# A change to a kernel

A Trainium2 kernel in raw Bass. Each change is traced through the code before it is run; then its result is given, and at the end why.

## The inputs

From the reference program:

~~~python
D_MODEL = 1024
BATCH = 1
SEQ = 1024
DEPTH = 1
ATT_HEADS = 8
ATT_HEAD_DIM = 64
ATT_WIDTH = ATT_HEADS * ATT_HEAD_DIM
Q_BLOCK = 128
FORGET_BIAS_CENTER = 2.0
GM_GROUPS = 4
GM_GROUP_DIM = 128
GM_WIDTH = GM_GROUPS * GM_GROUP_DIM
GM_CHUNK = 128
PEER_HEADS = 8
PEER_KEY_DIM = 256
PEER_HALF = PEER_KEY_DIM // 2
N_KEYS = 128
N_EXPERTS = N_KEYS * N_KEYS
PEER_TOPK = 16
PEER_TOK_BLOCK = 128
IN_COLS = 3 * ATT_WIDTH + ATT_HEADS + 2 * GM_WIDTH + 2 * D_MODEL
SPLIT_POINTS = (ATT_WIDTH, 2 * ATT_WIDTH, 3 * ATT_WIDTH, 3 * ATT_WIDTH + ATT_HEADS,
                3 * ATT_WIDTH + ATT_HEADS + 2 * GM_WIDTH,
                3 * ATT_WIDTH + ATT_HEADS + 2 * GM_WIDTH + D_MODEL)
EPS = 1e-6
kernel_name = "fox_gmlp_peer_adaln_hybrid"
_drawn_inputs = setup_inputs
def setup_inputs(seed: int = 0) -> dict:
    key = jax.random.key(seed)
    ks = jax.random.split(key, 20)
    nrm = jax.random.normal
    L, D = DEPTH, D_MODEL
    return {
        "x": nrm(ks[0], (BATCH, SEQ, D), jnp.float32),
        "c": nrm(ks[1], (BATCH, D), jnp.float32),
        "w_mod": nrm(ks[2], (L, D, 6 * D), jnp.float32) * (0.5 * D ** -0.5),
        "b_mod": nrm(ks[3], (L, 6 * D), jnp.float32) * 0.02,
        "norm1_g": 1.0 + 0.05 * nrm(ks[4], (L, D), jnp.float32),
        "w_in": nrm(ks[5], (L, D, IN_COLS), jnp.float32) * D ** -0.5,
        "b_forget": FORGET_BIAS_CENTER + 0.5 * nrm(ks[6], (L, ATT_HEADS), jnp.float32),
        "ln_v_g": 1.0 + 0.05 * nrm(ks[7], (L, GM_WIDTH), jnp.float32),
        "w_spatial": nrm(ks[8], (L, GM_GROUPS, GM_CHUNK, GM_CHUNK), jnp.float32) * GM_CHUNK ** -0.5,
        "b_spatial": 1.0 + 0.1 * nrm(ks[9], (L, GM_GROUPS, GM_CHUNK), jnp.float32),
        "w_branch_a": nrm(ks[10], (L, ATT_WIDTH, D), jnp.float32) * ATT_WIDTH ** -0.5,
        "w_branch_b": nrm(ks[11], (L, GM_WIDTH, D), jnp.float32) * GM_WIDTH ** -0.5,
        "w_out": nrm(ks[12], (L, D, D), jnp.float32) * D ** -0.5,
        "norm2_g": 1.0 + 0.05 * nrm(ks[13], (L, D), jnp.float32),
        "w_query": nrm(ks[14], (L, D, PEER_HEADS * PEER_KEY_DIM), jnp.float32) * D ** -0.5,
        "sub_keys": nrm(ks[15], (L, PEER_HEADS, 2, N_KEYS, PEER_HALF), jnp.float32) * PEER_HALF ** -0.5,
        "expert_u": nrm(ks[16], (L, N_EXPERTS, D), jnp.float32) * D ** -0.5,
        "expert_v": nrm(ks[17], (L, N_EXPERTS, D), jnp.float32) * PEER_HEADS ** -0.5,
        "final_g": 1.0 + 0.05 * nrm(ks[18], (D,), jnp.float32),
    }
def setup_inputs(seed=0):
    import zlib
    import numpy as np
    out = dict(_drawn_inputs(seed))
    spreads = {}
    factors = {'b_mod': 3.358,
     'norm1_g': 4.522,
     'b_forget': 2.716,
     'ln_v_g': 8.0,
     'b_spatial': 4.318,
     'norm2_g': 14.066}
    for name, (base, spread) in spreads.items():
        noise = np.random.default_rng([zlib.crc32(name.encode()), seed]).standard_normal(out[name].shape)
        drawn = base * np.exp(spread * noise) if base else spread * noise
        out[name] = __import__('jax').numpy.asarray(drawn.astype(out[name].dtype))
    for name, factor in factors.items():
        out[name] = (out[name] * factor).astype(out[name].dtype)
    return out
~~~

## The kernel

This version passes the check below. Parts that the changes do not touch are left out, as marked.

~~~python
from contextlib import ExitStack
import concourse.bass as bass
from concourse import mybir
F32 = mybir.dt.float32
F32R = mybir.dt.float32r
BF16 = mybir.dt.bfloat16
F16 = mybir.dt.float16
U32 = mybir.dt.uint32
ALU = mybir.AluOpType
ACT = mybir.ActivationFunctionType
AX = mybir.AxisListType
P = 128
D = 1024
SEQ = 1024
KD = D // P
TT = SEQ // P
HALF = 512
NH, DH = 8, 64
AW = NH * DH
GG, GD = 4, 128
GW = GG * GD
PH, TOPK, NKEYS = 8, 16, 128
PHALF = 128
NEXP = NKEYS * NKEYS
EPS = 1e-6
CW = 256
# ... lines 27 to 31 left out
DENSE = SEQ - GATHERED * P
HD = DENSE // 2
# ... lines 34 to 41 left out
        self.nc, self.ctx, self.kept = nc, ctx, KEEP
        self.early, self.early_sems = ExitStack(), []
        self.second, self.second_sems = ExitStack(), []
        self.psum = ctx.enter_context(nc.psum_tensor("psum", [P, 8, HALF], F32))
        self.bank = [self.psum[:, n, :] for n in range(8)]
    def sem(self, name, lasting=False):
        stack, sems = {False: (self.early, self.early_sems), RETRIEVE: (self.second, self.second_sems)}.get(lasting, (None, None))
        s = (stack or self.ctx).enter_context(self.nc.semaphore(name))
        if stack:
            sems.append(s)
        return s
# ... lines 53 to 74 left out
    def at(self, name, kb, shape, dt=F32):
        return self.nc.alloc_sbuf_tensor_at(name, shape, dt, offset=BASE + int(kb * KB))
# ... lines 77 to 86 left out
        self.hi = core.at(name + "_hi", kb_hi, shape, F32R)
        self.lo = core.at(name + "_lo", kb_lo, shape, F32R)
class Part:
    def __init__(self, halves, at):
        self.hi, self.lo = halves.hi[:, at], halves.lo[:, at]
# ... lines 92 to 94 left out
    def __init__(self, core, tag, raw, hi, lo, cw=CW, free=4, lasting=False):
# ... lines 96 to 103 left out
    def load(self, sp, s, i, parts, ahead=False):
# ... lines 105 to 124 left out
    def channels_unit(self, nc, pe, bank, s, nb, x, half, unit, kbs=range(KD), xk=0):
# ... lines 126 to 141 left out
    cols = slice(first * KD, end * KD)
# ... lines 143 to 151 left out
        self.squares = core.at(f"{tag}_squares", kb_squares, [P, D])
        self.tmp = [core.at(f"{tag}_tmp{k}", kb_tmp + 2 * k, [P, HALF]) for k in range(4)]
        self.ss, self.root, self.rstd = (core.at(f"{tag}_s{k}", kb_sums + k / 8, [P, TT]) for k in range(3))
# ... lines 155 to 164 left out
        at = slice(half * TT // 2, (half + 1) * TT // 2)
        nc.scalar.activation(self.root[:, at], self.ss[:, at], ACT.Sqrt).then_inc(self.root_done, 1)
    def invert(self, nc, dve, half):
        at = slice(half * TT // 2, (half + 1) * TT // 2)
# ... lines 169 to 185 left out
        self.nc, self.core, self.t, self.ring, self.sk, self.w_query, self.sub_keys, self.h = nc, core, t, ring, sk, w_query, sub_keys, h
        self.sk_t = core.at("rt_sk_t", 144, [P, 2 * PH, NKEYS])
        self.sk_in, self.sk_turned, self.sc_copied = (core.sem(f"rt_{n}", RETRIEVE) for n in ("sk_in", "sk_turned", "sc_copied"))
    def sync(self, sp):
        self.ring.load(sp, 0, 0, [(0, self.w_query[0, :, 0:CW])], ahead=True)
        for n in range(2):
            sp.dma_start(self.sk[:, n * PH:(n + 1) * PH, :], self.sub_keys[0, n * PH // 2:(n + 1) * PH // 2].rearrange(
                "h p k d -> k (h p) d")).then_inc(self.sk_in, 16)
# ... lines 194 to 222 left out
        self.nc, self.core, self.t, self.begin = nc, core, t, begin
# ... lines 224 to 229 left out
        self.first = Halves(core, "mg_first", 112, 116, [P, 4, CW])
# ... lines 231 to 236 left out
        self.g1, self.scaled, self.squares = (core.at(f"ro_{n}", 84 + 4 * k, [P, D]) for k, n in enumerate(("g1", "scaled", "squares")))
        self.tmp = [core.at(f"ro_tmp{k}", 184 + 4 * k, [P, KD, P]) for k in range(2)]
        self.ss, self.root, self.rstd = (core.at(f"ro_s{k}", 192 + k / 8, [P, TT]) for k in range(3))
# ... lines 240 to 242 left out
        self.units = [(0, b, half, side) for side in (1, 0) for b in range(2) for half in (1, 0)] + [
            (c, b, half, side) for c in range(1, self.NC) for b in range(2) for half in range(2) for side in range(2)]
# ... lines 245 to 248 left out
        self.x2_done, self.squared, self.averaged, self.rooted, self.xn_done, self.turned, self.affine, self.halved = (
            core.sem(f"ro_{n}") for n in ("x2_done", "squared", "averaged", "rooted", "xn_done", "turned", "affine", "halved"))
# ... lines 251 to 256 left out
        cols = slice(c * CW, (c + 1) * CW)
# ... lines 258 to 275 left out
        at = self.out_columns(c) * CW
# ... lines 277 to 384 left out
    def weigh(self, dve, n):
        nc = self.nc
        c, b, half, side = self.units[n]
        to, k = slice(half * HALF, (half + 1) * HALF), 2 * half
        own, other = (4, 2 * b + half) if c == 0 else (k, k + 1)
        dve.wait_ge(self.products, n + 1)
        dve.wait_ge(self.gate_open, 2 * c + b + 1)
        if n == 2:
            dve.wait_ge(self.attended, self.ATTENDED)
        nc.vector.tensor_tensor(self.part[other if side else own][:], self.core.bank[self.bank(n)], self.gate[b][:, side, to],
                                ALU.mult).then_inc(self.evicted, 1)
        if side == (c > 0):
            dve.drain()
            nc.vector.tensor_tensor(self.part[own][:], self.part[own][:], self.part[other][:], ALU.add)
            dve.drain()
            split(nc, self.m.hi[:, 2 * c + b, to], self.m.lo[:, 2 * c + b, to], self.part[own][:]).then_inc(self.gate_used, 1)
            if c == 0:
                dve.drain()
# ... lines 403 to 443 left out
        c, b, half, side = self.units[n]
# ... lines 445 to 454 left out
        ops = [(a[:, k0 + k, b * P:(b + 1) * P], v[k]) for a, v in ((w.lo, hi), (w.hi, lo), (w.hi, hi)) for k in range(4)]
        return [(n, m, len(ops), out, lhsT, rhs) for m, (lhsT, rhs) in enumerate(ops)]
    def merge(self, pe, ops):
        for n, m, end, out, lhsT, rhs in ops:
# ... lines 459 to 518 left out
def front(nc, core, t, x, c_in, b_mod, norm1_g, norm2_g, ln_v_g, b_forget, norm, ring, ring_g, w_in, w_mod, w_spatial, b_spatial,
# ... lines 520 to 527 left out
    root, rstd = core.at("gm_root", 194.375, [P, TT]), core.at("gm_rstd", 194.5, [P, TT])
# ... lines 529 to 547 left out
    stored, qk_hi = core.sems("pj_stored", 4, True), core.sem("pj_qk_hi")
# ... lines 549 to 553 left out
    multiplied, summed, gates_ready, gates_turned, rows_ready = (
        core.sem(f"gm_{n}") for n in ("multiplied", "summed", "gates_ready", "gates_turned", "rows_ready"))
    groups = [("u", COL_U, 2, 4), ("gv", COL_GV, 2, TT), ("f", COL_F, 1, 2), ("v", COL_V, 2, TT), ("qk", 0, 4, 4)]
    slots = [(kind, col + CW * c, c, per) for kind, col, n, per in groups for c in range(n)]
    first = [sum(slot[3] for slot in slots[:n]) for n in range(len(slots) + 1)]
    at_slot = {kind: [n for n, slot in enumerate(slots) if slot[0] == kind][-1] for kind, _, _, _ in groups}
    GV, F, V, LAST = at_slot["gv"], at_slot["f"], at_slot["v"], len(slots) - 1
# ... lines 561 to 575 left out
    mx, neg, total, inv = (core.keep(f"at_s{n}", [P, 4]) for n in range(4))
    q_in, k_in, decay_in = core.sems("at_q_in", 2), core.sems("at_k_in", 2), core.sems("at_decay_in", 2)
    scored, logits, shifted, exped, scaled, turned_p, weight_raised, weight_lowered, weighed, folded = (
        core.sem(f"at_{n}") for n in ("scored", "logits", "shifted", "exped", "scaled", "turned", "weight_raised",
                                      "weight_lowered", "weighed", "folded"))
# ... lines 581 to 583 left out
    AHEAD_GATES = 2
# ... lines 585 to 596 left out
        half = 1 - n // 4
        return n % 4, slice(half * HALF, (half + 1) * HALF)
    units = [(g, half) for g in range(GG) for half in range(2)]
    def free_at(n):
        return first[n - 1] + ring.FREE if n else 0
    with nc.Block() as block:
# ... lines 603 to 1196 left out
        def _(act):
# ... lines 1198 to 1215 left out
            def affine(n):
# ... lines 1217 to 1219 left out
                if n >= 4:
                    act.wait_ge(norm.halved, n - 3)
                    nc.scalar.activation(h.hi[:, k, half * HALF:(half + 1) * HALF], src, ACT.Identity, bias=t.b1[:, k:k + 1],
                                         scale=t.a1[:, k:k + 1])
                nc.scalar.activation(norm.tmp[n % 4][:], src, ACT.Identity, bias=t.b1[:, k:k + 1],
                                     scale=t.a1[:, k:k + 1]).then_inc(norm.affine, 1)
# ... lines 1226 to 1251 left out
            for n, (kind, col, c, per) in enumerate(slots):
# ... lines 1253 to 1257 left out
                for j in range(per):
# ... lines 1259 to 1268 left out
                    elif kind == "f":
                        ins = nc.scalar.activation(z[0:NH, j * HALF:(j + 1) * HALF], bank[0:NH, :], ACT.Identity,
                                                   bias=t.b_forget[0:NH, 0:1])
# ... lines 1272 to 1295 left out
            def exp(u):
# ... lines 1297 to 1299 left out
                nc.scalar.activation(prob[u % 4][:, 0:n], prob[u % 4][:, 0:n], ACT.Exp, bias=neg[:, u % 4:u % 4 + 1],
                                     scale=DH ** -0.5, accum_out=total[:, u % 4:u % 4 + 1]).then_inc(exped, 1)
# ... lines 1302 to 1395 left out
class Ahead:
# ... lines 1397 to 1402 left out
        self.nc, self.core, self.t, self.h = nc, core, t, h
# ... lines 1404 to 1406 left out
        self.un_in, self.stored = core.sems("ah_un_in", 2, True), core.sems("ah_stored", 2, True)
# ... lines 1408 to 1411 left out
        at = self.core.at
# ... lines 1413 to 1419 left out
        at = self.core.at
# ... lines 1421 to 1428 left out
    def load_columns(self, sp, n, m):
        sp.wait_ge(self.hidden, n * 2 + 2)
        step, e = divmod(self.block(n), 2)
# ... lines 1432 to 1439 left out
    def load(self, sp, n, m):
# ... lines 1441 to 1463 left out
    def hide(self, pe, n, m, half):
# ... lines 1465 to 1469 left out
        to = slice(half * HD, (half + 1) * HD)
        ops = [(a[:, k, :], b[:, k, to]) for a, b in ((self.ut_lo[m], self.h.hi), (self.ut_hi[m], self.h.lo), (self.ut_hi[m], self.h.hi))
# ... lines 1472 to 1475 left out
    def upper(self, act, n, m):
        for q in range(2):
            act.wait_ge(self.turned, (n - self.HEADS) * 2 + (q + 5))
            act.wait_ge(self.hidden, n * 2 + 2)
            self.nc.scalar.activation(self.ut(self.ut_hi, m, q), self.turn_bank[q].rearrange("p (k n) -> p k n", k=4),
                                      ACT.Copy).then_inc(self.hi_out, 1)
    def lower(self, act, n, m):
        for q in range(2):
            act.wait_ge(self.left, (n - self.HEADS) * 2 + (q + 1))
            self.nc.scalar.activation(self.ut(self.ut_lo, m, q), self.turn_bank[q].rearrange("p (k n) -> p k n", k=4),
                                      ACT.Copy).then_inc(self.lo_out, 1)
    def gelu(self, act, n, half, first=False):
# ... lines 1488 to 1497 left out
def retrieve(nc, core, t, ring, begin, w_query, h, pick_i, pick_j, gate, ahead, h_rows):
# ... lines 1499 to 1526 left out
    with nc.Block() as block:
# ... lines 1528 to 1598 left out
        def _(pe):
            ahead.prime_tensor(pe)
            def units(d, half, j):
                ring.channels_unit(nc, pe, core.bank[j % 2], d % 2, j % 2, h, half, d * U + j)
            def scores(h, half):
                pe.wait_ge(q_copied, h * U + 2 * half + 2)
                for m in range(2 * half, 2 * half + 2):
                    pe.wait_ge(sc_copied, 4 + h * U + m - 1)
                    for k in range(4):
                        tt, p = 2 * m + k // 2, k % 2
# ... lines 1609 to 1646 left out
        def _(act):
            ahead.prime_scalar(act)
            def exponentials(h):
# ... lines 1650 to 1652 left out
                for tt in range(TT):
                    ins = nc.scalar.activation(gate[:, tt, h * TOPK:(h + 1) * TOPK], best[:, tt, :], ACT.Exp,
                                               bias=lowest[:, tt:tt + 1], accum_out=esum[:, tt, h:h + 1])
# ... lines 1656 to 1721 left out
        def _(dve):
# ... lines 1723 to 1803 left out
            def conclude_last(h):
# ... lines 1805 to 1812 left out
                for p, pick in enumerate((pick_i, pick_j)):
                    first, second = (last_hot[:, p, :, a, :].rearrange("p (t k) b -> p t k b", t=TT) for a in range(2))
# ... lines 1815 to 1822 left out
            LAST = PH - 1
# ... lines 1824 to 1834 left out
class Scatter:
    G = 16
    def __init__(self, nc, core, t, ahead):
        self.nc, self.core, self.t, self.ahead = nc, core, t, ahead
# ... lines 1839 to 1852 left out
        self.stored, self.first_stored = core.sems("sc_stored", 2), core.sem("sc_first_stored")
        self.FIRST_STEPS = 4
    GATE_SCALE = 2.0 ** 15
    def prepare(self, pick_i, pick_j, gate, g_row, g_gate):
        nc, core, t = self.nc, self.core, self.t
# ... lines 1858 to 1896 left out
    def vector(self, dve, then):
        nc = self.nc
        keys = self.iota[:].unsqueeze(1).to_broadcast([P, self.G // 2, NKEYS, 2])
        for g in range(self.GROUPS):
            s = g % 2
            if g >= 2:
                dve.wait_ge(self.placed, g - 1)
            nc.vector.tensor_tensor(self.hot_j[s][:], keys, self.pairs(self.jt, g), ALU.is_equal)
            nc.vector.tensor_tensor(self.hot_i[s][:], keys, self.pairs(self.it, g), ALU.is_equal)
            dve.drain()
            nc.vector.tensor_tensor(self.hot_g[0][s][:], self.hot_j[s][:], self.pairs(self.gp[0], g), ALU.mult)
            nc.vector.tensor_tensor(self.hot_g[1][s][:], self.hot_j[s][:], self.pairs(self.gp[1], g), ALU.mult).then_inc(self.hot_dve, 1)
            then(g)
    def tensor(self, pe, then):
# ... lines 1911 to 1914 left out
        for g in range(self.GROUPS):
            pe.wait_ge(self.hot_dve, g + 1)
            for q in range(self.G // 4):
                if g >= 1:
                    pe.wait_ge(self.evicted, 4 * (g - 1) + q + 1)
                for tt in range(4):
                    pair, one = (q * 4 + tt) // 2, tt % 2
# ... lines 1922 to 1937 left out
    def scalar(self, act, then):
# ... lines 1939 to 1941 left out
        for g in range(self.GROUPS):
# ... lines 1943 to 1946 left out
            for q in range(self.G // 4):
                act.wait_ge(self.copied, 4 * g + q + 1)
                b0 = (g % self.NG) * self.G + q * 4
                self.nc.scalar.activation(self.w[s][:, :, b0:b0 + 4], self.core.bank[4 + q].rearrange("p (t j) -> p j t", t=4), ACT.Copy,
                                          scale=1.0 / self.GATE_SCALE).then_inc(self.evicted, 1)
# ... lines 1952 to 1961 left out
    def store(self, eng, tile, first=0, end=NKEYS // 2, done=None):
        eng.dma_start(self.t.w_dram[first:end, :, tile:tile + 1, :].rearrange("c j b n -> j c (b n)"),
                      self.w[tile % 2][:, 2 * first:2 * end, :].rearrange("p (c e) t -> p c (e t)", e=2)).then_inc(
                          done or self.stored[tile % 2], 16)
    def stored_first(self, eng):
        eng.wait_ge(self.stored[0], (self.TILES + 1) // 2 * 16)
        eng.wait_ge(self.stored[1], (self.TILES // 2 - 1) * 16)
        eng.wait_ge(self.first_stored, 16)
    def sync(self, sp, then):
        ahead = self.ahead
        for k in range(1, 3):
            ahead.load(sp, *self.job(k))
        for g in range(self.GROUPS):
            tile, k = g // self.NG, g // 3
            if k < self.JOBS and g % 3 < 2:
                ahead.store(sp, self.job(k)[0], g % 3)
            if k + 3 < self.JOBS and g % 3 == 1:
                ahead.load(sp, *self.job(k + 3))
            if g % self.NG == self.NG - 1 and tile < self.TILES - 1:
                sp.wait_ge(self.evicted, 4 * (g + 1))
                self.store(sp, tile)
            then(g)
    def stored_all(self, eng):
        for s in range(2):
            eng.wait_ge(self.stored[s], self.TILES // 2 * 16)
def experts(nc, core, t, expert_u, expert_u_t, expert_v, h, h_rows, acc, g_row, g_gate, ahead, scatter, end):
    PRIME = 24
    NSTEP = NKEYS // 2
    NB = DENSE // t.WB
    NKEPT = 4
    KEPT = NKEPT // 2
    NU = DENSE // P - KEPT
    PERIOD = 4
# ... lines 1995 to 1998 left out
    vn = core.at("ex_vn", 164, [P, 4, HALF])
    vh = Halves(core, "ex_v", 172, 180, [P, 4, HALF])
    w = [core.at(f"ex_w{s}", 84 + 5 * s, [P, NB, 2 * t.WB]) for s in range(2)]
# ... lines 2002 to 2008 stand in the diff
    FIRST_PARTS = ((1, 2), (3, 4), (5, 6, 7), (8, 9), (10, 11), (12, 13), (14, 15, 16), (17, 18), (19, 20), (21, 22), (23, 24, 25), (26, 27))
    PEELED = len(FIRST_PARTS) // PERIOD
    u_row = [core.at(f"ex_u_row{k}", 140 + 4 * k, [P, D]) for k in range(3)]
    v_row = [core.at(f"ex_v_row{k}", 152 + 4 * k, [P, D]) for k in range(3)]
# ... lines 2013 to 2016 left out
    un_in, vn_in, w_in = core.sem("ex_un_in"), core.sem("ex_vn_in"), core.sems("ex_w_in", 2)
    u_row_in, v_row_in = core.sems("ex_u_row_in", 3), core.sems("ex_v_row_in", 3)
    u_hi, u_lo, v_hi, v_lo, hidden, gelued, weighed, c_hi, c_lo, summed, added = (
        core.sem(f"ex_{n}") for n in ("u_hi", "u_lo", "v_hi", "v_lo", "hidden", "gelued", "weighed", "c_hi", "c_lo",
                                      "summed", "added"))
    row_used, dot_gelued, pre_in, cleared, indexed, carried = (
        core.sem(f"ex_{n}") for n in ("row_used", "dot_gelued", "pre_in", "cleared", "indexed", "carried"))
    zeroed = core.sem("ex_zeroed")
# ... lines 2025 to 2028 left out
    def units(j):
        return 2 if j % PERIOD == PERIOD - 1 or late[0] and j == PERIOD + 1 else 4
# ... lines 2031 to 2034 left out
    def blocks(j):
        return units(j) // 2
    def blocks_before(i, j, n):
        if late[0]:
            return i * (PER // 2 - 1) + (LATE + LATE_BEFORE[j] // 2 + n)
        return i * (PER // 2) + (j // PERIOD * (PER // 2) + 2 * (j % PERIOD) + n)
    def periods(eng, first, last):
        for start, end, is_late in ((first, LATE, False), (LATE, last, True)):
# ... lines 2043 to 2045 left out
    def c_set(j):
        return 1 if j % 2 else j % PERIOD
    def x(j, n, first=False):
        if first:
            return first_out[j][n]
        return act_out[n % 2] if n < 2 or j % 2 == 0 else pre[n % 2]
    def whole(j, e):
        return e == 0 or j % 2 == 0
    def v_flat(v):
        return v[:].rearrange("p (k a) n -> p k (a n)", a=2)
    ORDER = (("share", 0), ("kept", 0), ("share", 1), ("kept", 1), ("share", 2))
# ... lines 2057 to 2062 left out
    def load_u(sp, i, j, first=False):
        c, n = i * PERIOD + j, blocks(j)
        if not first:
            sp.wait_ge(u_lo, blocks_before(i, j, PRIME))
        sp.dma_start(un[:, 0:n].rearrange("p e k x -> p (e k x)"),
                     expert_u_t[bass.ds(c, 1), :, 0:n, :].rearrange("c p e f -> p (c e f)")).then_inc(un_in, 16)
    def load_v(sp, i, j):
        sp.wait_ge(v_hi, i * PERIOD + (j + PRIME))
        sp.wait_ge(v_lo, i * PERIOD + (j + PRIME))
        sp.dma_start(vn[:], v_rows[:, bass.ds(i * (2 * PERIOD) + j // 2 * 4, 4), j % 2 * HALF:(j % 2 + 1) * HALF]).then_inc(vn_in, 16)
    def load_w(sp, c, s):
        sp.wait_ge(weighed, c * 4 + (PRIME - 4))
        sp.dma_start(w[s][:].rearrange("p b n -> p (b n)"),
                     t.w_dram[bass.ds(c, 1)].rearrange("c j b n -> j (c b n)")).then_inc(w_in[s], 16)
    def load_pre(sp, i, second=False):
        sp.wait_ge(c_lo, i * (4 * PERIOD) + ((16 if second else 8) + PRIME))
        n = i + (ahead.EVERY - LATE) if second else i
        for half in range(2):
            sp.dma_start(pre[half][:], ahead.dram[bass.ds(n, 1), :, half, :].rearrange("a e t -> e (a t)")).then_inc(pre_in, 16)
    NI = NSTEP // PERIOD - 1
# ... lines 2083 to 2085 left out
    def share_banks(j, hiding=4):
        return [(n - j) % 4 for n in ((0, 1, 2) if hiding == 4 else (2, 0, 1))]
    with nc.Block() as block:
        @block.sync
        def _(sp):
# ... lines 2091 to 2104 left out
            for half in range(2):
                sp.wait_ge(ahead.stored[half], ahead.BLOCKS * 16)
            scatter.stored_all(sp)
            def step(i, j):
                load_u(sp, i, j + 3)
                load_w(sp, i * PERIOD + (j + 3), (j + 1) % 2)
                load_v(sp, i, j + 1)
                if j == 0 or late[0] and j == 2:
                    load_pre(sp, i, j == 2)
            for i in periods(sp, 0, NI):
                for j in range(PERIOD):
                    step(i, j)
            step(NI, 0)
# ... lines 2118 to 2124 stand in the diff
            def gather(all_rows, to, s, col, done):
                nc.gpsimd.indirect_dma_start(to[:], None, all_rows, bass.IndirectOffsetOnAxis(row[s][:, col:col + 1], 0)).then_inc(done, 16)
            def refill(c, s, slot, all_rows, to, col, done):
# ... lines 2128 to 2145 left out
            pool.wait_ge(scatter.stored[1], scatter.TILES // 2 * 16)
            pool.wait_ge(scatter.first_stored, 16)
            nc.gpsimd.memset(acc[:, KEPT:TT, :].rearrange("p t d -> p (t d)"), 0.0).then_inc(zeroed, 1)
            with pool.Fori(0, NSTEP // 2 - 1) as i:
                for s in range(2):
                    rows(i * 2 + s, s)
            rows(NSTEP - 2, 0)
            rows(NSTEP - 1, 1, last=True)
        @block.tensor
        def _(pe):
            late[0] = False
            pe.sem_inc(hidden, PRIME)
            pe.sem_inc(summed, PRIME)
            def hide(n, bank):
                e, half = n // 2, n % 2
                ops = [(ut(a, e, k), b[:, k, half * HD:(half + 1) * HD])
                       for a, b in ((h.lo, h.hi), (h.hi, h.lo), (h.hi, h.hi)) for k in range(KD)]
# ... lines 2163 to 2170 stand in the diff
                if not kept:
                    last.then_inc(summed, 1)
            def u_split(i, j, e):
                pe.wait_ge(u_hi, blocks_before(i, j, e + 1 + PRIME))
                pe.wait_ge(u_lo, blocks_before(i, j, e + 1 + PRIME))
            def freed(i, unit):
                kind, j, n = unit
                if kind == "hide":
                    pe.wait_ge(gelued, before(i, j, n + 1 + PRIME))
                else:
# ... lines 2181 to 2187 stand in the diff
                    held[bank] = unit
                    return core.bank[bank]
                if hiding:
                    for n, bank in enumerate(hide_banks(j)):
                        if n % 2 == 0:
                            u_split(i, j + 2, n // 2)
                        take(bank, ("hide", j + 2, n))
                        hide(n, bank)
                pe.wait_ge(c_lo, i * (4 * PERIOD) + (4 * (j // 2 * 2 + 2) + PRIME))
                pe.wait_ge(v_hi, i * PERIOD + (j + 1 + PRIME))
                pe.wait_ge(v_lo, i * PERIOD + (j + 1 + PRIME))
# ... lines 2199 to 2207 stand in the diff
                        pe.wait_ge(ahead.lo_out, 2 * (ahead.BLOCKS - ahead.HEADS) + 2)
                        pe.wait_ge(ahead.gelued, 2 * ahead.BLOCKS + 2)
# ... lines 2210 to 2220 left out
            LATEST = {0: ("hide", 2, -1), 1: ("share", -1, 1), 2: ("share", -1, 2), 3: ("share", -1, 2)}
            for i in periods(pe, 0, NI):
                held = dict(LATEST)
                for j in range(PERIOD):
# ... lines 2225 to 2232 stand in the diff
            act.sem_inc(u_hi, PRIME)
            act.sem_inc(v_hi, PRIME)
            act.sem_inc(gelued, PRIME)
            act.sem_inc(c_hi, PRIME)
            def split_u(i, j, e):
# ... lines 2238 to 2245 left out
                nc.scalar.activation(ut_block(h.hi, e), un[:, e], ACT.Copy).then_inc(u_hi, 1)
            def split_v(c):
# ... lines 2248 to 2271 stand in the diff
                        act.wait_ge(hidden, before(i, j, n + 1 + PRIME))
                        if n < 2:
# ... lines 2274 to 2276 left out
                        nc.scalar.activation(x(j, n)[:], core.bank[banks[n]][:, 0:HD], ACT.Gelu_apprx_tanh).then_inc(gelued, 1)
                    if j % 2 == 0 and n % 2:
                        upper_block(i, j, n // 2)
            def gelu_dots(c, part):
                act.wait_ge(row_used, c * SLOTS + (SLOTS // 2 * part + SLOTS // 2 - 1))
                to = slice(3 * part, 3 * part + 3)
                nc.scalar.activation(act_dot[:, to], dot[:, to], ACT.Gelu_apprx_tanh)
                act.drain()
                for k in range(3 * part, 3 * part + 3):
                    last = nc.scalar.activation(coef[:, k:k + 1], gates[:, bass.ds(c * ROWS + k, 1)], ACT.Copy, scale=act_dot[:, k:k + 1])
                last.then_inc(dot_gelued, 1)
            def indices(c, s, n=2 * ROWS):
                nc.scalar.activation(row[s][:, 0:n], g_rows[:, bass.ds(c * ROWS, n)], ACT.Copy).then_inc(indexed, 1)
# ... lines 2290 to 2293 left out
            def step(i, j, splitting=False, hides=None, parts=None):
# ... lines 2295 to 2301 left out
                if j % 2:
                    act.wait_ge(summed, i * (PERIOD * NU) + ((j + 1) * NU + PRIME))
# ... lines 2304 to 2324 left out
            for half in range(2):
                act.wait_ge(ahead.stored[half], ahead.BLOCKS * 16)
            for n in range(4):
                first_gelu(1, n)
                upper(0, 0, n, True)
                if n % 2:
                    split_u(0, 2, n // 2)
            gelu_dots(0, 0)
            for n in range(4):
                upper(0, 1, n, True)
            act.wait_ge(c_lo, 8 + PRIME)
            split_v(0)
            gelu(0, 2, hide_banks(0))
            for c in range(PEELED * PERIOD):
                j = c % PERIOD
                step(c // PERIOD, j, True, hide_banks(j + 1),
                     [(p // 2, p % 2, (p // 2 + 1) % 2) for p in FIRST_PARTS[c]])
            for i in periods(act, PEELED, NI):
# ... lines 2343 to 2350 stand in the diff
            late[0] = False
            dve.sem_inc(u_lo, PRIME)
            dve.sem_inc(v_lo, PRIME)
            dve.sem_inc(c_lo, PRIME)
            dve.sem_inc(added, PRIME)
            dve.sem_inc(weighed, PRIME)
            def split_u(i, j, e):
                dve.wait_ge(u_hi, blocks_before(i, j, e + 1 + PRIME))
                nc.vector.tensor_tensor(ut_block(h.lo, e), un[:, e], ut_block(h.hi, e).bitcast(F32), ALU.subtract).then_inc(u_lo, 1)
            def split_v(c):
                dve.wait_ge(v_hi, c + (1 + PRIME))
                nc.vector.tensor_tensor(vh.lo[:], vn[:], vh.hi[:].bitcast(F32), ALU.subtract).then_inc(v_lo, 1)
            def row_dot(c, k):
                dve.wait_ge(u_row_in[k % 3], rows_in(c, k))
                nc.vector.tensor_tensor_reduce(out=u_row[k % 3][:], in0=u_row[k % 3][:], in1=h_rows[:, k % 3, :], scale=1.0,
                                               scalar=0.0, op0=ALU.mult, op1=ALU.add, accum_out=dot[:, k:k + 1]).then_inc(row_used, 1)
            def row_add(c, k):
                if k % 3 == 0:
                    dve.wait_ge(dot_gelued, c * 2 + (k // 3 + 1))
                to = acc[:, DENSE // P + k % 3, :]
# ... lines 2371 to 2388 stand in the diff
                if e == 0:
                    dve.wait_ge(w_in[s], i * (PERIOD // 2 * 16) + (j // 2 * 16 + 16))
                dve.wait_ge(gelued, before(i, j, 2 * e + 2 + PRIME))
                g = act_block[:].rearrange("p (b t) -> p b t", t=t.WB)
                nc.vector.tensor_tensor(g, g, w[s][:, :, e * t.WB:(e + 1) * t.WB], ALU.mult).then_inc(weighed, 2)
            def weigh(i, j, n, first=False):
                e, half, s = n // 2, n % 2, j % 2
                if n == 0:
                    dve.wait_ge(w_in[s], i * (PERIOD // 2 * 16) + (j // 2 * 16 + 16))
                if n < units(j):
                    dve.wait_ge(gelued, before(i, j, n + 1 + PRIME))
                elif n == 2:
                    dve.wait_ge(pre_in, i * 64 + (j // PERIOD * 32 + 32 - 32 * LATE) if late[0] else i * 32 + 32)
                g = x(j, n, first)[:].rearrange("p (b t) -> p b t", t=t.WB)
                nc.vector.tensor_tensor(g, g, w[s][:, half * NB // 2:(half + 1) * NB // 2, e * t.WB:(e + 1) * t.WB],
                                        ALU.mult).then_inc(weighed, 1)
            def pair(c, k):
                if k < 3:
                    row_dot(c, 3 + k)
                else:
                    row_dot(c + 1, k - 3)
                row_add(c, k)
            def shares(i, j, banks, splitting=0, part=None):
                c = i * PERIOD + j
                def add(n):
                    to = acc[:, KEPT + n, j % 2 * HALF:(j % 2 + 1) * HALF]
                    dve.wait_ge(summed, c * NU + (n + 1 + PRIME))
                    nc.vector.tensor_tensor(to, core.bank[banks[n]], to, ALU.add).then_inc(added, 1)
                for n in range(NU):
                    if n < splitting:
                        split_u(i, j + 3, n)
                    if part:
                        pair(part[0], part[1] + n)
                    if j >= 0:
                        add(n)
                dve.drain()
# ... lines 2425 to 2444 left out
            nc.vector.memset(core.psum[:, 4:8, :].rearrange("p b n -> p (b n)"), 0.0).then_inc(cleared, 1)
# ... lines 2446 to 2466 left out
            def step(i, j, parts=None):
                c = i * PERIOD + j
                parts = parts or [(c + 2, 0), (c + 2, 3)]
                shares(i, j, share_banks(j, units(j + 2)), blocks(j + 3), parts[0])
                if j % 2:
                    for e in range(2):
                        lower_block(i, j + 2, e)
                split_v(c + 1)
                hides(i, j, parts[1])
                for r, k in parts[2:]:
                    for n in range(3):
                        pair(r, k + n)
            for c in range(PEELED * PERIOD):
                j = c % PERIOD
                step(c // PERIOD, j, [(p // 2, 3 * (p % 2)) for p in FIRST_PARTS[c]])
# ... lines 2482 to 2522 stand in the diff
        sp.dma_start(self.fg[:], self.final_g.rearrange("(a d) -> a d", a=1).to_broadcast([P, D])).then_inc(self.g_in[1], 16)
        for k, c in enumerate(self.ORDER):
# ... lines 2525 to 2545 stand in the diff
                dve.wait_ge(self.g_in[1], 16)
# ... lines 2547 to 2571 stand in the diff
        core = Core(nc, ctx)
        t = core
        t.ident, t.ident_bf = core.keep("ident", [P, P]), core.keep("ident_bf", [P, P], BF16)
# ... lines 2575 to 2577 left out
        t.cols, t.b_forget = core.keep("cols", [P, 80]), core.keep("b_forget_col", [P, 1])
# ... lines 2579 to 2581 left out
        t.b_mod, t.norm1_g, t.norm2_g = t.cols[:, KD:7 * KD], t.cols[:, 7 * KD:8 * KD], t.cols[:, 8 * KD:9 * KD]
        t.gate_rows = core.dram("gate_rows", [2, D])
        t.qk_dram, t.gate_dram = core.dram("qk_dram", [2, 2 * AW, SEQ]), core.dram("gate_dram", [2 * D, SEQ])
# ... lines 2585 to 2620 left out
        acc = core.at("acc", 0, [P, TT, D])
        end = Finish(nc, core, t, final_g, acc, out)
# ... lines 2623 to 2642 left out
~~~

## The check

Each version is built for the chip and then run in the instruction-level simulator with its race detector on. The run must end, and the outputs must be finite and agree with the reference within bounds. A version can fail by a data race, a semaphore race, a deadlock, NaN or inf, wrong values, a read of memory that it has not written, or a refusal by the build. The simulator fills memory that was never written with NaN and refuses most reads of bytes that still belong to an earlier tile. The race detector takes semaphore waits and drains, with what follows from them, as order. Queue order serves between TensorE's matmuls and transposes, except in the row-tile case below; on another engine it does not order a compute instruction's write after an earlier compute instruction's read, whatever the distance. It also counts as data races, when nothing orders them, two engines on one PSUM bank and 32-partition quadrant, reads included; two matmuls from different row tiles of one tiling mode into one bank and quadrant; and two Pool instructions in which different Q7 cores both read or both write the same 16 partitions, the cores being counted from each operand's start partition. A wait on an engine's compute instruction covers its earlier compute instructions. Most reads of SBUF or PSUM bytes last written under another tensor's name are refused, padding included.

## Change 1, to the kernel above

~~~diff
--- before.py
+++ after.py
@@ -2002,7 +2002,9 @@
     act_block = core.at("ex_g", 196, [P, DENSE])
     act_out = [act_block[:, s * HD:(s + 1) * HD] for s in range(2)]
     c_hi_at, c_lo_at = ([[core.at(f"ex_c_{n}{s}{e}", kb, [P, DENSE], F32R) for e, kb in enumerate(kbs)] for s, kbs in enumerate(sets)]
-                        for n, sets in (("hi", ((64, 66.5), (74, 76.5), (0, 2.5))), ("lo", ((69, 71.5), (79, 81.5), (5, -3.875)))))
+                        for n, sets in (("hi", ((64, 66.5), (74, 76.5), (0, 2.5), (188, 190.5))),
+                                     ("lo", ((69, 71.5), (79, 81.5), (5, -3.875), (193, 84)))))
+    LAST = 3
     pre = [core.at(f"ex_pre{k}", kb, [P, HD]) for k, kb in enumerate((-1.375, 94))]
     first_out = [[core.at(f"ex_first{j}{n}", kb + 1.25 * n, [P, HD]) for n in range(4)] for j, kb in enumerate((180, 172))]
     FIRST_TURN = scatter.GROUPS - scatter.NG
@@ -2118,7 +2120,7 @@
             load_v(sp, NI, 2)
             load_v(sp, NI, 3)
             sp.wait_ge(hidden, ALL_HIDDEN)
-            end.sync(sp)
+            end.sync(sp, lambda: sp.wait_ge(v_hi, NSTEP + PRIME))
         @block.gpsimd
         def _(pool):
             u_all, v_all = expert_u[0], expert_v[0]
@@ -2163,8 +2165,8 @@
                 for m, (lhsT, rhs) in enumerate(ops):
                     last = nc.tensor.matmul(core.bank[bank][:, 0:HD], lhsT, rhs, start=m == 0, stop=m == len(ops) - 1)
                 last.then_inc(hidden, 1)
-            def share(s, tt, out, kept, v):
-                ops = [(a[s if e < 2 else 1][e % 2][:, tt * P:(tt + 1) * P], b(e))
+            def share(s, odd, tt, out, kept, v):
+                ops = [(a[s if e < 2 else odd][e % 2][:, tt * P:(tt + 1) * P], b(e))
                        for a, b in ((c_lo_at, v[0]), (c_hi_at, v[1]), (c_hi_at, v[0])) for e in range(4)]
                 for m, (lhsT, rhs) in enumerate(ops):
                     last = nc.tensor.matmul(out, lhsT, rhs, start=m == 0 and not kept, stop=m == len(ops) - 1, skip_group_check=kept)
@@ -2181,7 +2183,7 @@
                     pe.wait_ge(added, i * (PERIOD * NU) + (j * NU + n + 1 + PRIME))
             in_turn = [lambda e: vh.hi[:, e, :], lambda e: vh.lo[:, e, :]]
             at_end = [lambda e: h.hi[:, e // 2, e % 2 * HALF:(e % 2 + 1) * HALF], lambda e: h.lo[:, e // 2, e % 2 * HALF:(e % 2 + 1) * HALF]]
-            def step(i, j, held, hiding=True, v=in_turn):
+            def step(i, j, held, hiding=True, v=in_turn, odd=1):
                 s, dh = c_set(j // 2 * 2), j % 2
                 def take(bank, unit):
                     freed(i, held[bank])
@@ -2199,9 +2201,9 @@
                 banks = share_banks(j, units(j + 2) if hiding else 4)
                 for kind, n in ORDER:
                     if kind == "share":
-                        share(s, KEPT + n, take(banks[n], ("share", j, n)), False, v)
+                        share(s, odd, KEPT + n, take(banks[n], ("share", j, n)), False, v)
                     else:
-                        share(s, n, core.bank[4 + 2 * n + dh], True, v)
+                        share(s, odd, n, core.bank[4 + 2 * n + dh], True, v)
             def among(g):
                 if g > FIRST_TURN:
                     if g == FIRST_TURN + 1:
@@ -2225,8 +2227,10 @@
                     step(i, j, held)
                 assert {bank: unit[0] for bank, unit in held.items()} == {0: "hide", 1: "share", 2: "share", 3: "share"} or late[0]
             held = dict(LATEST)
-            for j in range(PERIOD):
-                step(NI, j, held, j < PERIOD - 2, at_end if j == PERIOD - 1 else in_turn)
+            for j in range(2):
+                step(NI, j, held)
+            step(NI, 2, held, False, at_end, LAST)
+            step(NI, 3, held, False, in_turn, LAST)
         @block.scalar
         def _(act):
             late[0] = False
@@ -2248,24 +2252,24 @@
                 act.wait_ge(vn_in, c * 16 + 16)
                 act.wait_ge(summed, c * NU + PRIME)
                 nc.scalar.activation(vh.hi[:], vn[:], ACT.Copy).then_inc(v_hi, 1)
-            def split_last_v():
-                act.wait_ge(vn_in, NSTEP * 16)
+            def split_v_at_end():
+                act.wait_ge(vn_in, (NSTEP - 1) * 16)
                 act.wait_ge(hidden, ALL_HIDDEN)
                 nc.scalar.activation(h.hi[:, 0:2, :], v_flat(vn), ACT.Copy).then_inc(v_hi, 1)
             def first_gelu(j, n):
                 act.wait_ge(hidden, 4 * j + n + 1 + PRIME)
                 nc.scalar.activation(x(j, n, True)[:], core.bank[n][:, 0:HD], ACT.Gelu_apprx_tanh).then_inc(gelued, 1)
-            def upper(i, j, n, first=False):
+            def upper(i, j, n, first=False, last=False):
                 e, half = n // 2, n % 2
                 act.wait_ge(weighed, i * (4 * PERIOD) + (4 * j + n + 1 + PRIME))
-                nc.scalar.activation(c_hi_at[c_set(j)][e][:, half * HD:(half + 1) * HD], x(j, n, first)[:], ACT.Copy).then_inc(c_hi, 1)
-            def upper_block(i, j, e):
+                nc.scalar.activation(c_hi_at[LAST if last else c_set(j)][e][:, half * HD:(half + 1) * HD], x(j, n, first)[:], ACT.Copy).then_inc(c_hi, 1)
+            def upper_block(i, j, e, last=False):
                 if not whole(j, e):
                     for n in (2, 3):
-                        upper(i, j, n)
+                        upper(i, j, n, last=last)
                     return
                 act.wait_ge(weighed, i * (4 * PERIOD) + (4 * j + 2 * e + 2 + PRIME))
-                nc.scalar.activation(c_hi_at[c_set(j)][e][:], act_block[:], ACT.Copy).then_inc(c_hi, 2)
+                nc.scalar.activation(c_hi_at[LAST if last else c_set(j)][e][:], act_block[:], ACT.Copy).then_inc(c_hi, 2)
             def gelu(i, j, banks):
                 for n in range(4):
                     if n < units(j):
@@ -2343,8 +2347,13 @@
                 for j in range(PERIOD):
                     step(i, j, True, hide_banks(j + 1))
             step(NI, 0, True, hide_banks(1), [(NSTEP - 2, 0, 0), (NSTEP - 2, 1, 1, ROWS)])
-            step(NI, 1, False, None, [(NSTEP - 1, 0, 0), (NSTEP - 1, 1, 0, 0)])
-            split_last_v()
+            act.wait_ge(u_lo, blocks_before(NI, 3, 1 + PRIME))
+            for e in range(2):
+                upper_block(NI, 3, e, True)
+            split_v_at_end()
+            gelu_dots(NSTEP - 1, 0)
+            split_v(NSTEP - 1)
+            gelu_dots(NSTEP - 1, 1)
             end.scalar(act)
         @block.vector
         def _(dve):
@@ -2371,18 +2380,20 @@
                 dve.wait_ge(v_row_in[k % 3], rows_in(c, k))
                 nc.vector.scalar_tensor_tensor(out=to, in0=v_row[k % 3][:], scalar=coef[:, k:k + 1], in1=to,
                                                op0=ALU.mult, op1=ALU.add).then_inc(row_used, 1)
-            def lower(i, j, n, first=False):
+            def lower(i, j, n, first=False, last=False):
                 e, to = n // 2, slice(n % 2 * HD, (n % 2 + 1) * HD)
                 dve.wait_ge(c_hi, i * (4 * PERIOD) + (4 * j + n + 1 + PRIME))
-                nc.vector.tensor_tensor(c_lo_at[c_set(j)][e][:, to], x(j, n, first)[:], c_hi_at[c_set(j)][e][:, to].bitcast(F32),
+                s = LAST if last else c_set(j)
+                nc.vector.tensor_tensor(c_lo_at[s][e][:, to], x(j, n, first)[:], c_hi_at[s][e][:, to].bitcast(F32),
                                         ALU.subtract).then_inc(c_lo, 1)
-            def lower_block(i, j, e):
+            def lower_block(i, j, e, last=False):
                 if not whole(j, e):
                     for n in (2, 3):
-                        lower(i, j, n)
+                        lower(i, j, n, last=last)
                     return
+                s = LAST if last else c_set(j)
                 dve.wait_ge(c_hi, i * (4 * PERIOD) + (4 * j + 2 * e + 2 + PRIME))
-                nc.vector.tensor_tensor(c_lo_at[c_set(j)][e][:], act_block[:], c_hi_at[c_set(j)][e][:].bitcast(F32),
+                nc.vector.tensor_tensor(c_lo_at[s][e][:], act_block[:], c_hi_at[s][e][:].bitcast(F32),
                                         ALU.subtract).then_inc(c_lo, 2)
             def weigh_block(i, j, e):
                 s = j % 2
@@ -2482,41 +2493,55 @@
             for i in periods(dve, PEELED, NI):
                 for j in range(PERIOD):
                     step(i, j)
-            step(NI, 0)
-            c = NI * PERIOD + 1
-            shares(NI, 1, share_banks(1, units(3)), 0, (c + 2, 0))
+            c = NSTEP - 2
+            shares(NI, 0, share_banks(0, units(2)), blocks(3), (c, 0))
+            split_v(c - 1)
+            weigh_block(NI, 3, 0)
+            for n in (2, 3):
+                weigh(NI, 3, n)
+            pair(c, 3)
             for e in range(2):
-                lower_block(NI, 3, e)
+                lower_block(NI, 3, e, True)
+            pair(c, 4)
+            dve.wait_ge(v_hi, NSTEP - 1 + PRIME)
+            nc.vector.tensor_tensor(h.lo[:, 0:2, :], v_flat(vn), h.hi[:, 0:2, :].bitcast(F32), ALU.subtract).then_inc(v_lo, 1)
+            pair(c, 5)
+            def add(j, n):
+                to = acc[:, KEPT + n, j % 2 * HALF:(j % 2 + 1) * HALF]
+                dve.wait_ge(summed, (NI * PERIOD + j) * NU + (n + 1 + PRIME))
+                banks = share_banks(1, units(3)) if j == 1 else share_banks(j)
+                nc.vector.tensor_tensor(to, core.bank[banks[n]], to, ALU.add).then_inc(added, 1)
+            def share_ended(j, n):
+                dve.wait_ge(summed, (NI * PERIOD + j) * NU + (n + 1 + PRIME))
+            pair(c + 1, 0)
+            add(1, 0)
+            add(1, 1)
+            pair(c + 1, 1)
+            add(1, 2)
             split_v(c + 1)
-            for k in range(3):
-                row_add(NSTEP - 1, 3 + k)
-            dve.wait_ge(v_hi, NSTEP + PRIME)
-            nc.vector.tensor_tensor(h.lo[:, 0:2, :], v_flat(vn), h.hi[:, 0:2, :].bitcast(F32), ALU.subtract).then_inc(v_lo, 1)
-            shares(NI, 2, share_banks(2))
-            def add_last(n):
-                to = acc[:, KEPT + n, HALF:D]
-                dve.wait_ge(summed, (NSTEP - 1) * NU + (n + 1 + PRIME))
-                nc.vector.tensor_tensor(to, core.bank[share_banks(PERIOD - 1)[n]], to, ALU.add).then_inc(added, 1)
-            end.vector(dve, add_last)
+            pair(c + 1, 2)
+            end.vector(dve, lambda k: row_add(NSTEP - 1, 3 + k), add, share_ended)
 class Finish:
-    ORDER = (5, 6, 7, 2, 3, 4, 0, 1)
-    LOADS = (0, 2, 3, 5, 6, 8)
-    ADDS = {2: (0,), 3: (1,), 4: (2,)}
+    ORDER = (5, 6, 7, 2, 3, 0, 4, 1)
+    LOADS = (0, 2, 3, 5, 6, 7, 8)
+    LATER = 2
     def __init__(self, nc, core, t, final_g, acc, out):
         self.nc, self.core, self.t, self.final_g, self.acc, self.out = nc, core, t, final_g, acc, out
         self.xs = [core.at(f"fi_xs{n}", kb, [P, size, D]) for n, (kb, size) in enumerate(((40, 6), (104, 2)))]
         self.g2, self.fg = core.at("fi_g2", 112, [P, D]), core.at("fi_fg", 116, [P, D])
         self.squares = core.at("fi_squares", 120, [P, D])
         self.ss, self.root, self.inv = (core.at(f"fi_s{k}", 124 + k / 8, [P, TT]) for k in range(3))
+        self.eps = core.at("fi_eps", 124.5, [P, 1])
         self.x_in, self.g_in = core.sems("fi_x_in", len(self.LOADS) - 1), core.sems("fi_g_in", 2)
-        self.summed, self.squared, self.averaged, self.rooted, self.normed, self.stored = (
-            core.sem(f"fi_{n}") for n in ("summed", "squared", "averaged", "rooted", "normed", "stored"))
+        self.summed, self.rooted, self.normed, self.stored = (core.sem(f"fi_{n}") for n in ("summed", "rooted", "normed", "stored"))
     def x(self, k, n=1):
         tiles, k = (self.xs[0], k) if k < 6 else (self.xs[1], k - 6)
         return tiles[:, k, :] if n == 1 else tiles[:, k:k + n, :]
-    def sync(self, sp):
+    def sync(self, sp, values_loaded):
         sp.dma_start(self.g2[:], self.t.gate_rows[1:2, :].to_broadcast([P, D])).then_inc(self.g_in[0], 16)
         for load, (k, end) in enumerate(zip(self.LOADS, self.LOADS[1:])):
+            if load == self.LATER:
+                values_loaded()
             c, n = self.ORDER[k], end - k
             src = self.t.x2_dram[c * P:(c + n) * P, :]
             sp.dma_start(self.x(k, n), src if n == 1 else src.rearrange("(t p) d -> p t d", p=P)).then_inc(self.x_in[load], 16)
@@ -2525,21 +2550,17 @@
             sp.wait_ge(self.normed, k + 1)
             sp.dma_start(self.out[0, c * P:(c + 1) * P, :], self.x(k)).then_inc(self.stored, 16)
         sp.wait_ge(self.stored, TT * 16)
-    def vector(self, dve, add_last):
+    def vector(self, dve, row_add, add, share_ended):
         nc, acc = self.nc, self.acc
-        def total(k):
-            c = self.ORDER[k]
-            moe = self.core.psum[:, 4 + 2 * c:6 + 2 * c, :].rearrange("p b n -> p (b n)") if c < 2 else acc[:, c, :]
-            nc.vector.tensor_tensor(acc[:, c, :], moe, self.g2[:], ALU.mult)
-            for n in self.ADDS.get(k, ()):
-                add_last(n)
-            dve.drain()
+        def weigh(c, cols):
+            moe = acc[:, c, cols] if c >= 2 else self.core.bank[4 + 2 * c + cols.start // HALF]
+            nc.vector.tensor_tensor(acc[:, c, cols], moe, self.g2[:, cols], ALU.mult)
+        def total(c, cols):
+            k = self.ORDER.index(c)
             dve.wait_ge(self.x_in[max(n for n, at in enumerate(self.LOADS) if at <= k)], 16)
-            nc.vector.tensor_tensor(self.x(k), self.x(k), acc[:, c, :], ALU.add).then_inc(self.summed, 1)
-        def average(k):
-            dve.wait_ge(self.squared, k + 1)
-            nc.vector.tensor_scalar(self.ss[:, k:k + 1], self.ss[:, k:k + 1], 1.0 / D, EPS, ALU.mult, ALU.add).then_inc(self.averaged, 1)
-        def norm(k):
+            return nc.vector.tensor_tensor(self.x(k)[:, cols], self.x(k)[:, cols], acc[:, c, cols], ALU.add)
+        def norm(c):
+            k = self.ORDER.index(c)
             dve.wait_ge(self.rooted, k + 1)
             nc.vector.reciprocal(self.inv[:, k:k + 1], self.root[:, k:k + 1])
             if k == 0:
@@ -2547,25 +2568,65 @@
             dve.drain()
             nc.vector.scalar_tensor_tensor(out=self.x(k), in0=self.x(k), scalar=self.inv[:, k:k + 1], in1=self.fg[:],
                                            op0=ALU.mult, op1=ALU.mult).then_inc(self.normed, 1)
+        whole, half = slice(0, D), (slice(0, HALF), slice(HALF, D))
+        nc.vector.memset(self.eps[:], EPS)
         dve.wait_ge(self.g_in[0], 16)
-        for k in range(TT + 3):
-            if k < TT:
-                total(k)
-            if 2 <= k < TT + 2:
-                average(k - 2)
-            if k >= 3:
-                norm(k - 3)
+        row_add(0)
+        add(2, 0)
+        row_add(1)
+        dve.drain()
+        weigh(5, whole)
+        weigh(6, whole)
+        add(2, 1)
+        row_add(2)
+        dve.drain()
+        total(5, whole).then_inc(self.summed, 1)
+        weigh(7, whole)
+        total(6, whole).then_inc(self.summed, 1)
+        add(2, 2)
+        dve.drain()
+        total(7, whole).then_inc(self.summed, 1)
+        for c in (2, 3, 0):
+            weigh(c, half[0])
+        norm(5)
+        for c in (2, 3, 0):
+            total(c, half[0])
+        norm(6)
+        for c in (4, 1):
+            weigh(c, half[0])
+        add(3, 0)
+        dve.drain()
+        weigh(2, half[1])
+        for c in (4, 1):
+            total(c, half[0])
+        dve.drain()
+        total(2, half[1]).then_inc(self.summed, 1)
+        norm(7)
+        add(3, 1)
+        weigh(0, half[1])
+        dve.drain()
+        weigh(3, half[1])
+        share_ended(3, 2)
+        weigh(1, half[1])
+        dve.drain()
+        total(3, half[1]).then_inc(self.summed, 1)
+        total(0, half[1]).then_inc(self.summed, 1)
+        add(3, 2)
+        norm(2)
+        weigh(4, half[1])
+        norm(3)
+        total(4, half[1]).then_inc(self.summed, 1)
+        norm(0)
+        total(1, half[1]).then_inc(self.summed, 1)
+        norm(4)
+        norm(1)
     def scalar(self, act):
-        for k in range(TT + 1):
-            if k < TT:
-                act.wait_ge(self.summed, k + 1)
-                if k:
-                    act.drain()
-                self.nc.scalar.activation(self.squares[:], self.x(k), ACT.Square, accum_out=self.ss[:, k:k + 1])
-                act.drain().then_inc(self.squared, 1)
-            if k:
-                act.wait_ge(self.averaged, k)
-                self.nc.scalar.activation(self.root[:, k - 1:k], self.ss[:, k - 1:k], ACT.Sqrt).then_inc(self.rooted, 1)
+        for k in range(TT):
+            act.wait_ge(self.summed, k + 1)
+            self.nc.scalar.activation(self.squares[:], self.x(k), ACT.Square, accum_out=self.ss[:, k:k + 1])
+            act.drain()
+            self.nc.scalar.activation(self.root[:, k:k + 1], self.ss[:, k:k + 1], ACT.Sqrt, bias=self.eps[:],
+                                      scale=1.0 / D).then_inc(self.rooted, 1)
 def decoder_layer(nc, x, c, w_mod, b_mod, norm1_g, w_in, b_forget, ln_v_g, w_spatial, b_spatial, w_branch_a, w_branch_b,
           w_out, norm2_g, w_query, sub_keys, expert_u, expert_v, final_g, expert_u_t, out):
     with ExitStack() as ctx:
~~~

### Trace

1. The diff in order.
 - `c_hi_at`/`c_lo_at` gain set 3 (hi 188, 190.5; lo 193, 84), and `LAST = 3`.
 - `end.sync` takes a callback that waits on `v_hi`.
 - `share` and `step` on PE take `odd`, the set used for e = 2, 3.
 - The PE tail runs (NI,2) from `h` (`at_end`) and (NI,3) from `vh` (`in_turn`).
 - The ACT tail splits value 62 into `h.hi` and value 63 into `vh.hi`.
 - `upper*`/`lower*` take `last`.
 - The DVE tail is rewritten with single `pair` and `add` calls.
 - `Finish` gets a new `ORDER`, new `LOADS`, an `eps` tile, half-tile `weigh`/`total`, and a `Sqrt` with bias and scale. `squared` and `averaged` go.

2. Sizes. `memset(acc[:, KEPT:TT, :])` with KEPT = 2, together with three gathered tiles (`acc[:, DENSE // P + k % 3, :]`, eight tiles in all), gives DENSE = 640 and HD = 320. NSTEP = 64 and NI = 15, so the last steps are c = 60..63. NU = 3. A [P, 640] fp32 tile takes 2.5 KiB.

3. Does set 3 land on live bytes? hi covers 188..193 and lo0 covers 193..195.5. lo1 covers 84..86.5, inside `w[0]` (84..89). `w[0]` last holds the weights of (NI,2). Step (NI,0) loads only `w[1]`, and the DVE tail there weighs (NI,3), which is odd and reads `w[1]`. The drain closing `shares(NI, 0, ...)` lies between earlier reads of `w[0]` and the write at 84. For 188..196, ACT waits `u_lo` at `blocks_before(NI, 3, 1 + PRIME)`; the address of `un` is left out, but that wait covers its last reader. The DVE lower follows through `c_hi`. Each set-3 tile is fully written under its own name: two halves of 320, or one whole 640.

4. Could the tail deadlock? With PRIME left off, ACT `split_v_at_end` needs `vn_in` 63*16 and all hides. SP `load_v(NI,2)` needs `v_hi`/`v_lo` 62, given by `split_v(61)`. The hides in PE step 1 need the `added` counts of (NI,0), done by `shares(NI, 0, ...)`. That makes `v_hi` 63, then DVE makes `v_lo` 63, and `load_v(NI,3)` goes. ACT `split_v(63)` needs `summed` 189, the end of PE step 2. That step takes `share_banks(2)` = [2,3,0], freed by the `add(1, n)` calls, all placed before DVE waits `v_hi` 64. SP's callback waits for the same 64 and holds nothing those need. No cycle appears.

5. Do row counts still match? Pairs run (62,0..2), (62,3..5), (63,0..2), then row adds 3..5. `gelu_dots(63, 0)` sits before `split_v(63)` on ACT and needs only dots issued by `pair(62,5)`. `gelu_dots(63, 1)` needs pairs through (63,2), which DVE issues after `split_v(63)`. The order of `row_used` increments is the old one. `row_add` k = 3 waits `dot_gelued` 128, the last increment ACT gives.

6. Banks for the adds: j = 1 uses `share_banks(1, units(3))` = [1,3,0], the list PE uses while hiding. j = 2 gives [2,3,0] and j = 3 gives [1,2,3], both with `hiding` false on PE. They agree.

7. Is the new `Sqrt` sound? It computes sqrt(ss/1024 + eps), and the Trainium skill's ScalarE page allows scale and a [P,1] bias in one ACTIVATE. `eps` at 124.5 is clear of `inv` at 124.25, and its memset precedes the first `summed` increment that ACT waits for. The `act.drain()` orders the accumulator output before `Sqrt`, and `squares` before the next `Square`. `norm` waits `rooted` k+1. The increments run 5, 6, 7, 2, 3, 0, 4, 1, as in `ORDER`.

8. PSUM reads by `weigh` for c < 2. `weigh(0, half[0])` reads bank 4 and `weigh(1, half[0])` bank 6. PE last writes these in step 2 (dh = 0), closed by `add(2, 2)` waiting `summed` 189. Bank 5 is read after `add(3, 1)`; `ORDER` puts kept 0 before share 1, so it is finished. Bank 7 follows `share_ended(3, 2)`. PSUM is ordered.

9. Where does `weigh` write? `nc.vector.tensor_tensor(acc[:, c, cols], ...)`, and `acc = core.at("acc", 0, [P, TT, D])`. Tile 0 is KiB 0..4 and tile 1 is KiB 4..8. Set 2 of the coefficients lies there too: hi at 0 and 2.5, lo0 at 5. That is free space during the loop because kept tiles 0 and 1 live in PSUM. So who reads set 2 last?

10. PE step (NI,3) takes `s = c_set(j // 2 * 2)` = c_set(2) = 2. `share` then reads `a[2][e][:, tt*P:(tt+1)*P]` for e = 0, 1 and tt = 2, 0, 3, 1, 4. `odd` = LAST changes only e = 2, 3. The bytes at 0..7.5 KiB therefore stay live until `summed` 192, the last share of step 3.

11. Does the DVE wait for that? The sequence is `add(2, 2)` (189), drain, `total(7)`, then `for c in (2, 3, 0): weigh(c, half[0])`. The third writes KiB 0..2, which is columns 0..511 of `c_hi_at[2][0]`, the stationary data of tt 0..3. The waits between `add(2, 2)` and this write are only `x_in` for tile 7. The first wait on any step-3 share is `add(3, 0)`, later in the code. PE, for its part, waits in step 3 only on `c_lo`, `v_hi` and `v_lo` 64 and bank frees (`added`), none incremented after this write as a guard. Nothing orders the write against PE's reads.

12. More of the same. `weigh(1, half[0])` writes KiB 4..6, over hi1 columns 384.. and lo0 columns 0..255, also before `add(3, 0)`. `weigh(0, half[1])` writes KiB 2..4 after `summed` 191, while the tt = 4 share reads hi0 at 2..2.5 and hi1 at 3.5 KiB onward, past that guard. In the former code tiles 0 and 1 were totalled at k = 6, 7, after `add_last(2)`. That wait went with the rewrite; `share_ended(3, 2)` guards only `weigh(1, half[1])`.

13. Weighing. The counts and the banks hold. The unordered DVE writes into `acc` tile 0, over coefficients that PE step (NI,3) still reads, exist on every schedule. Wrong values, or a refused read of bytes under another name, could follow from them, but the race itself is the forecast first failure.

Verdict before the run: it fails with a data race (chance of passing: 4 in 100).

### Result

The version failed with a data race.

~~~text
RaceCondition: Single-core race (core 0)
WRITE(acc_12374) without proper synchronization with prior op READ(ex_c_hi20_12395) which is PE instruction #16448, but this WRITE is only synchronized with PE instructions through #16427.
Prior Instruction I-17504 :  PE Matmult out=[dt.float32@psum_set+2560:[[4096, 128], [1, 512]]] in=[dt.float32r@ex_v_hi_12386_set:[[2048, 128], [1, 512]], dt.float32r@ex_c_hi20_12395_set:[[640, 128], [1, 128]]] start_tensor_calc=False stop_tensor_calc=False tile_size=(128, 128) tile_position=(0, 0) 
Current Instruction I-21400 : DVE TensorTensor out=[dt.float32@acc_12374_set:[[8192, 128], [1, 512]]] in=[dt.float32@psum_set+2048:[[4096, 128], [1, 512]], dt.float32@fi_g2_12377_set:[[1024, 128], [1, 512]]] op=AluOpType.mult 
~~~

## Trying a fix

Steps 9 to 12 found it. The WRITE is `weigh(0, half[0])`, bank 4 (`psum_set+2048`) into `acc` tile 0. PE #16448 is a step (NI,3) share for kept tile 0 into bank 5 (+2560), still reading `ex_c_hi20`; DVE is ordered only through PE #16427.

~~~diff
--- before.py
+++ after.py
@@ -2553,11 +2553,12 @@
     def vector(self, dve, row_add, add, share_ended):
         nc, acc = self.nc, self.acc
+        def moe(c, cols):
+            return acc[:, c, cols] if c >= 2 else self.core.bank[4 + 2 * c + cols.start // HALF]
         def weigh(c, cols):
-            moe = acc[:, c, cols] if c >= 2 else self.core.bank[4 + 2 * c + cols.start // HALF]
-            nc.vector.tensor_tensor(acc[:, c, cols], moe, self.g2[:, cols], ALU.mult)
+            nc.vector.tensor_tensor(moe(c, cols), moe(c, cols), self.g2[:, cols], ALU.mult)
         def total(c, cols):
             k = self.ORDER.index(c)
             dve.wait_ge(self.x_in[max(n for n, at in enumerate(self.LOADS) if at <= k)], 16)
-            return nc.vector.tensor_tensor(self.x(k)[:, cols], self.x(k)[:, cols], acc[:, c, cols], ALU.add)
+            return nc.vector.tensor_tensor(self.x(k)[:, cols], self.x(k)[:, cols], moe(c, cols), ALU.add)
         def norm(c):
             k = self.ORDER.index(c)
~~~

Tiles 0 and 1 are now scaled in place in banks 4 to 7, so no DVE write touches set 2. Banks 4 and 6 are idle in step 3; banks 5 and 7 are touched only after their kept shares end. Each `total` follows a drain and has one PSUM input. Counts and SBUF space are unchanged. The remaining risk is a second fault in the rewritten tail, whose left-out addresses cannot be checked. Chance of passing: 87 in 100.

The patched version passed the check.

The run confirms that the reported race is gone and that no second fault stops the check; the patched version was not run on a chip. The patch cures the fault without adding a wait, and keeps the early weighing. It gives up only the raw sums in banks 4 to 7, which nothing printed reads again. "has one PSUM input" holds for tiles 0 and 1 alone: the other `total` calls have none.

## Why change 1 failed

The rule, stated by the message, is that a write must be ordered after another engine's earlier read of the same bytes. The earlier kernel totalled tiles 0 and 1 at k = 6 and 7, after `add_last(2)` had waited for `summed` 192. A chip could be harmed too: the Trainium skill's overview calls unsynchronised concurrent access to one memory a real hazard, and PE could load overwritten coefficients. No run printed here shows that damage.

The trace in hindsight. The forecast was right. Steps 9 to 11 decided it.

Step 12 is false in one detail: "hi1 at 3.5 KiB onward". Column 512 of hi1 lies at 2.5 + 2 = 4.5 KiB, so `weigh(0, half[1])`, on KiB 2..4, meets the tt = 4 share only at hi0, 2..2.5. The step also leaves out kept tile 1, which likewise comes after the 191 guard and reads hi1 columns 128..255 at 3..3.5. Its other overlaps recount correctly. Step 4 is also false in one detail: the `add(1, n)` calls free banks 1, 3 and 0, so bank 2 of `share_banks(2)` is freed by an earlier unit's `gelued` or `added` count. Its conclusion that no cycle appears stands. The further unordered writes that step 12 names are absent from the patched version, which scales tiles 0 and 1 within PSUM.

Step 3 rests on the left-out address of `un`. The patched version keeps the wait order, banks, set 3 placement and `Sqrt` of steps 3 to 8, so its pass settles those doubts for the simulator only.

To carry over. When a rewritten tail moves the first write of an accumulator tile earlier, check which other tensors share its bytes and whether the wait in front covers the last instruction that reads them, not merely the PSUM bank being drained.
